# A change to a kernel

A Trainium2 kernel in raw Bass. Each change is traced through the code before it is run; then its result is given, and at the end why.

## The inputs

From the reference program:

~~~python
D_MODEL = 1024
BATCH = 1
SEQ = 256
DEPTH = 1
D_MIX = D_MODEL
GLA_HEADS = 4
GLA_DV = (D_MIX // 2) // GLA_HEADS
GLA_DK = GLA_DV // 2
GLA_LOWRANK = 16
GLA_TAU = 16.0
GLA_CHUNK = 16
ATT_HEADS = 8
ATT_HD = (D_MIX - GLA_HEADS * GLA_DV) // ATT_HEADS
DILATIONS = ((128, 1), (512, 4), (2048, 16))
ATT_BLOCK = 128
N_GROUPS = 4
EXPERTS_PER_GROUP = 8
N_EXPERTS = N_GROUPS * EXPERTS_PER_GROUP
TOP_K = 2
D_FF_EXPERT = 512
MOE_BLOCK = 128
EPS = 1e-6
GLA_QK = GLA_HEADS * GLA_DK
GLA_V = GLA_HEADS * GLA_DV
ATT_W = ATT_HEADS * ATT_HD
IN_SIZES = (GLA_QK, GLA_QK, GLA_V, GLA_V, GLA_LOWRANK, ATT_W, ATT_W, ATT_W)
IN_SPLITS = tuple(sum(IN_SIZES[:i + 1]) for i in range(len(IN_SIZES) - 1))
IN_COLS = sum(IN_SIZES)
CTX_LEN = 256
GRID_W = 64
CHUNK = 64
HG_DK = 128
HG_HEADS = D_MODEL // HG_DK
HG_DV = D_MODEL // HG_HEADS
HG_FDIM = HG_HEADS * HG_DK
HG_VDIM = HG_HEADS * HG_DV
ML_HEADS = 4
ML_DV = D_MODEL // ML_HEADS
ML_DK = ML_DV // 2
ML_QKDIM = ML_HEADS * ML_DK
def setup_inputs(seed=0):
    out = dict(first_inputs(seed))
    for name, value in second_inputs(seed + 1).items():
        if name != "x":
            out[name + "_2"] = value
    return out
def setup_inputs(seed=0):
    import zlib
    import numpy as np
    out = dict(_drawn_inputs(seed))
    spreads = {}
    factors = {'router_group_b': 6.566,
     'router_expert_b': 3.429,
     'ctx_2': 2.771,
     'b_ada_2': 2.693,
     'norm1_g_2': 8.0,
     'norm2_g_2': 11.787,
     'hg_lb_logits_2': 6.852,
     'hg_norm_g_2': 8.0,
     'ml_conv_b_2': 64.0,
     'ml_norm_g_2': 44.694,
     'b_group_2': 20.003,
     'b_router_2': 46.504,
     'final_norm_g_2': 7.995,
     'ml_conv_w_2': 6.702}
    for name, (base, spread) in spreads.items():
        noise = np.random.default_rng([zlib.crc32(name.encode()), seed]).standard_normal(out[name].shape)
        drawn = base * np.exp(spread * noise) if base else spread * noise
        out[name] = jnp.asarray(drawn.astype(out[name].dtype))
    for name, factor in factors.items():
        out[name] = (out[name] * factor).astype(out[name].dtype)
    return out
~~~

## The kernel

This version passes the check below. Parts that the changes do not touch are left out, as marked.

~~~python
from contextlib import ExitStack, contextmanager
import concourse.bass as bass
from concourse import mybir
ALU = mybir.AluOpType
ACT = mybir.ActivationFunctionType
AX_X = mybir.AxisListType.X
F32 = mybir.dt.float32
I32 = mybir.dt.int32
U8 = mybir.dt.uint8
P = 128
D = 1024
T = 256
TT = T // P
KD = D // P
# ... lines 15 to 23 left out
NE, NG, EPG = 32, 4, 8
FF = 512
KF = FF // P
SLOTS = 32
MAXBLK = 2 * T // SLOTS + NE
class Chain:
    def __init__(self, sem):
        self.sem, self.n = sem, 0
# ... lines 32 to 38 left out
def phase(nc, tag):
    sems = []
    with ExitStack() as st:
        def sb(name, shape, dt=F32):
            return st.enter_context(nc.sbuf_tensor(tag + name, shape, dt))
        def sem(name):
            sems.append(nc.alloc_semaphore(tag + name))
            return sems[-1]
        yield st, sb, sem
    nc.clear_and_free_semaphores(sems)
    nc.all_engine_barrier()
def setup(nc, stack):
# ... lines 51 to 54 left out
    c.ring = sb("weight_ring", [P, 6, KD * FF])
    c.h = sb("residual", [P, TT, D])
    c.ident = sb("ident", [P, P])
    c.ones = sb("ones", [P, P])
    c.neg_half = sb("neg_half", [P, 16])
# ... lines 60 to 70 left out
    c.ps = stack.enter_context(nc.psum_tensor("ps", [P, 8, BANK], F32))
    c.vch = Chain(stack.enter_context(nc.semaphore("vector_steps")))
# ... lines 73 to 102 left out
def piece(c, slot, n=FF, k=KD):
    return c.ring[:, slot, 0:k * n].rearrange("p (k n) -> p k n", k=k)
def load_one(c, sp, sems, u, which, W, e=None, third=None):
    e = bass.ds(u, 1) if e is None else e
    slot = 3 * u + which
    if which == 2:
        src = W[2][0, e].rearrange("o (p k) f -> p o (k f)", k=KF)
    else:
        src = W[which][0, e].rearrange("o (p k) f -> p o (k f)", k=KD)
    dst = c.ring[:, slot, :] if u < 2 else third[:, which, :]
    sp.dma_start(dst.rearrange("p (o n) -> p o n", o=1), src).then_inc(sems[slot], 16)
def load_cols(c, sp, sems, slot, w, a):
    sp.dma_start(piece(c, slot), w[0, :, a:a + 512].rearrange("(k p) n -> p k n", p=P)).then_inc(sems[slot], 16)
def row_view(ap, a, b, parts=P):
    return ap[0:1, a:b].to_broadcast([parts, b - a])
PT_GROUPS = [(it, jt, half) for it in range(TT) for jt in range(it + 1) for half in range(2)]
def mixer1(c, t, mod):
    nc, ps, h = c.nc, c.ps, c.h
    with phase(nc, "m1_") as (st, sb, sem):
# ... lines 122 to 127 left out
        stat = sb("stat", [P, 2, 16])
# ... lines 129 to 147 left out
        add = sb("add", [P, TT, T])
# ... lines 149 to 173 left out
        s_sq, s_stat, s_rstd, s_n = sem("squares"), sem("stat"), sem("rstd"), sem("normed")
# ... lines 175 to 209 left out
        def _(sp):
# ... lines 211 to 223 left out
            W = [t[x] for x in ("expert_w1", "expert_w3", "expert_w2")]
            for x in read_order[NX - 6:]:
                sp.wait_ge(*read(x))
                load_one(c, sp, c.s_e1, slots[x] // 3, slots[x] % 3, W)
        @block.gpsimd
        def _(pool):
            link = lambda ins: c.pch(pool, ins)
            pool.memset(c.neg_half[:], -0.5).then_inc(s_zero, 1)
# ... lines 232 to 238 left out
            pool.memset(c.ones[:], 1.0).then_inc(s_iota, 1)
            pool.wait_ge(s_stat, 1)
            pool.wait_ge(s_zero, 1)
            pool.tensor_tensor(stat[:, 1, 0:TT], stat[:, 0, 0:TT], c.neg_half[:, 0:TT], ALU.pow).then_inc(s_rstd, 1)
# ... lines 243 to 246 left out
            pool.dma_start(gn[:], row_view(t["gla_norm_g"], 0, GDV)).then_inc(s_gn, 16)
# ... lines 248 to 252 left out
            pool.tensor_tensor(stat[:, 1, 0:8], stat[:, 0, 0:8], c.neg_half[:, 0:8], ALU.pow).then_inc(s_orstd, 1)
        @block.tensor
        def _(pe):
# ... lines 256 to 290 left out
            def scores(it, heads, bank):
                w = (it + 1) * P
                for a in heads:
                    r = slice((a % 2) * 64, (a % 2) * 64 + 64)
# ... lines 295 to 298 left out
            def p_transposes(g):
                it, jt, half = PT_GROUPS[g]
# ... lines 301 to 305 left out
                for q in range(4):
                    last = pe.transpose(ps[:, g % 4, q * P:(q + 1) * P], src[:, half * 4 + q, jt * P:(jt + 1) * P], c.ident[:])
# ... lines 308 to 322 left out
            def level(l):
# ... lines 324 to 330 left out
                for hh in range(2):
                    for tile in range(TT if l < NLV else 1):
                        for par in range(2):
                            r = slice(par * 64, par * 64 + 64)
# ... lines 335 to 344 left out
            def mod_piece(i):
                pe.wait_ge(*has_come(ADA + i))
                if i == 0:
# ... lines 348 to 350 left out
                    pe.matmul(ps[:, 6, 0:4 * KD], brow[:], each[:].rearrange("k q i r -> k (q i r)"), start=True, stop=False, skip_group_check=True)
                w = piece(c, slots[ADA + i])
                for k in range(KD):
                    j = k % 4
                    last = pe.matmul(ps[32 * j:32 * j + 32, 7, :], mcs[:, k, 32 - 2 * i:64 - 2 * i], w[:, k, :],
                                     start=(i == 0 and k < 4), stop=(i == NP_ - 1 and k >= 4), skip_group_check=True)
                last.then_inc(s_mpart, 1)
            def mod_total():
                pe.wait_ge(s_mptk, 1)
                for q in range(4):
                    last = pe.matmul(ps[:, 6, q * KD:(q + 1) * KD], mpart[:, q * P:(q + 1) * P], pick[:, 0:KD],
                                     start=False, stop=(q == 3), skip_group_check=True)
# ... lines 363 to 416 left out
            def merge(tt, half, ks):
                for k in ks:
                    last = pe.matmul(ps[:, 4 + 2 * half + tt, :], nT[:, k, tt * P:(tt + 1) * P], piece(c, slots[WO + half])[:, k, :],
                                     start=(k == 4), stop=(k == 3))
                return last
            for half in range(2):
                pe.wait_ge(*has_come(WO + half))
# ... lines 424 to 434 left out
            for tt in range(TT):
                pe.wait_ge(s_cT, tt + 1)
                for half in range(2):
                    merge(tt, half, range(4)).then_inc(s_mix, 1)
        @block.scalar
        def _(act):
# ... lines 441 to 449 left out
            act.activation(junk, h[:, 1, :], ACT.Square, accum_out=stat[:, 0, 1:2]).then_inc(s_sq, 1)
            act.wait_ge(s_rstd, 1)
            act.activation(n[:, 1, :], h[:, 1, :], ACT.Copy, scale=stat[:, 1, 1:2]).then_inc(s_n, 1)
# ... lines 453 to 499 left out
            for g, (it, jt, half) in enumerate(PT_GROUPS):
                act.wait_ge(s_PT, g + 1)
                hs = slice(half * 4, half * 4 + 4)
# ... lines 503 to 534 left out
        def _(dve):
# ... lines 536 to 540 left out
            dve.tensor_tensor_reduce(sq[:], h[:, 0, :], h[:, 0, :], 1.0, 0.0, ALU.mult, ALU.add, stat[:, 0, 0:1]).then_inc(s_sq, 1)
            dve.wait_ge(s_sq, 2)
            dve.tensor_scalar(stat[:, 0, 0:TT], stat[:, 0, 0:TT], 1.0 / D, EPS, ALU.mult, ALU.add).then_inc(s_stat, 1)
            dve.wait_ge(s_rstd, 1)
            dve.tensor_scalar(n[:, 0, :], h[:, 0, :], stat[:, 1, 0:1], None, ALU.mult).then_inc(s_n, 1)
# ... lines 546 to 582 left out
            def take_s1(half):
                dve.wait_ge(s_S, half + 2)
                for par in range(2):
                    a = 4 * half + par
                    ins = dve.tensor_tensor(S1[:, a:a + 3:2, :], ps[:, (2, 0)[half] + par, :].rearrange("p (q n) -> p q n", q=2),
# ... lines 588 to 613 left out
            for i in range(2):
                link(dve.tensor_tensor_scan(G[:, i, :], c.ones[:, 0:1].to_broadcast([P, T]), zT[:, i, :],
# ... lines 616 to 649 left out
            for i2 in range(TT):
# ... lines 651 to 653 left out
                link(dve.tensor_reduce(stat[:, 0, i2 * 4:i2 * 4 + 4], sq[:, 0:512].rearrange("p (a n) -> p a n", a=4), AX_X, ALU.add))
            dve.tensor_scalar(stat[:, 0, 0:8], stat[:, 0, 0:8], 1.0 / GDV, EPS, ALU.mult, ALU.add).then_inc(s_ostat, 1)
            dve.wait_ge(s_orstd, 1)
            dve.wait_ge(s_gn, 16)
            for i2 in range(TT):
                o = n[:, i2, 0:512].rearrange("p (a n) -> p a n", a=4)
                link(dve.tensor_tensor(o, o, stat[:, 1, i2 * 4:i2 * 4 + 4][:, :, None].to_broadcast([P, 4, P]), ALU.mult))
                link(dve.tensor_tensor(o, o, gn[:, None, :].to_broadcast([P, 4, P]), ALU.mult))
                dve.tensor_tensor(n[:, i2, 0:512], n[:, i2, 0:512], gr[:, i2, :], ALU.mult).then_inc(s_cat, 1)
            for tt in range(TT):
                for half in range(2):
                    dve.wait_ge(s_mix, 2 * tt + half + 1)
                    link(dve.tensor_tensor(h[:, tt, half * 512:half * 512 + 512], h[:, tt, half * 512:half * 512 + 512],
                                           ps[:, 4 + 2 * half + tt, :], ALU.add))
O_HQ, O_HF, O_HV, O_HG = 0, 1024, 3072, 4096
O_MQ, O_MV, O_MI, O_MG, O_P11, O_P12 = 5120, 6144, 7168, 7184, 8208, 9232
def context(c, t, sb, sem, nT, sq, wide):
    ps = c.ps
# ... lines 672 to 697 left out
    half = sb("ctx_w", [P, 2, KD * 256])
# ... lines 699 to 715 left out
    stat = sb("ctx_stat", [P, 2, TT])
# ... lines 717 to 726 left out
    s_sq, s_rs, s_gm, s_xn = sem("ctx_squares"), sem("ctx_rstd"), sem("ctx_gain"), sem("ctx_normed")
# ... lines 728 to 732 left out
    def sp_group(sp, g):
        a = cols[g]
        sp.dma_start(half[:, g % 2, :].rearrange("p (k n) -> p k n", k=KD),
# ... lines 736 to 751 left out
    def pool_start(pool):
        pool.wait_ge(c.s_small, SMALL)
        pool.tensor_scalar(mcol[:, 1, :], c.modc[:, 1, KD:2 * KD], 1.0, None, ALU.add).then_inc(s_gm, 1)
        pool.wait_ge(s_gm, 1)
        pool.tensor_tensor(mcol[:, 0, :], c.gain2[:, 0, :], mcol[:, 1, :], ALU.mult).then_inc(s_gm, 1)
        pool.wait_ge(s_sq, 2)
        pool.tensor_scalar(stat[:, 0, :], stat[:, 0, :], 1.0 / D, EPS, ALU.mult, ALU.add).then_inc(s_rs, 1)
        pool.wait_ge(s_rs, 1)
        pool.tensor_tensor(stat[:, 1, :], stat[:, 0, :], c.neg_half[:, 0:TT], ALU.pow).then_inc(s_rs, 1)
    def act_squares(act):
        act.wait_ge(s_x, 16)
        for tt in range(TT):
            act.activation(wideF, xc[:, tt, :], ACT.Square, accum_out=stat[:, 0, tt:tt + 1]).then_inc(s_sq, 1)
            if tt == 0:
                act.wait_ge(s_sq, 1)
    def act_scale(act):
        act.wait_ge(s_rs, 2)
        for tt in range(TT):
            act.activation(xc[:, tt, :], xc[:, tt, :], ACT.Copy, scale=stat[:, 1, tt:tt + 1]).then_inc(s_xn, 1)
# ... lines 771 to 777 left out
    def act_rows(act):
        act.wait_ge(s_gm, 2)
# ... lines 780 to 849 left out
    def pe_main(pe, i):
# ... lines 851 to 854 left out
        w = half[:, g % 2, :].rearrange("p (k n) -> p k n", k=KD)
# ... lines 856 to 858 left out
        for j in range(2):
# ... lines 860 to 865 left out
            if kind in ("mv", "hv"):
                mm = pe.matmul(o, c.ones[0:1, :], brow[:, g % 2, :], start=False, stop=True)
# ... lines 868 to 922 left out
        link = lambda ins: c.vch(dve, ins)
        link(dve.memset(Vm[:, :, MDV:VW], 1.0))
        dve.memset(Xc, 0.0).then_inc(s_pad, 1)
    def dve_step(dve, i):
        link = lambda ins: c.vch(dve, ins)
# ... lines 928 to 937 left out
        if i == 2:
            dve.wait_ge(s_ln, 1)
            link(dve.tensor_tensor(LF, LF, az, ALU.subtract))
            one = c.ones[0:MH, 0:1].to_broadcast([MH, T])
# ... lines 942 to 973 left out
        if i in at_step and groups[at_step[i]][0] in ("mk", "hf"):
# ... lines 975 to 988 left out
            else:
# ... lines 990 to 993 left out
                for j in range(2):
# ... lines 995 to 997 left out
                    link(dve.tensor_tensor_scan(fs, fs, c.ones[:, 0:1].to_broadcast([P, T]), 1.0, ALU.mult, ALU.mult))
# ... lines 999 to 1007 left out
def moe(c, t, w, last):
    nc, ps, h = c.nc, c.ps, c.h
    with phase(nc, w["tag"]) as (st, sb, sem):
        NR = NG + NE
        STATIC = NE - 2
        SETS = w["sets"]
        TURNS = STATIC // SETS
        mod = w.get("mod")
        gain, shift = c.egain, c.eshift
        if mod is not None:
# ... lines 1018 to 1022 left out
        stat = sb("stat", [P, 2, 4])
# ... lines 1024 to 1026 left out
        rb = sb("rb", [P, NR])
        gl = sb("group_logits", [P, TT, NG])
        el = sb("expert_logits", [P, TT, NE])
        tri = sb("tri", [P, P])
# ... lines 1031 to 1036 left out
        ghot = sb("ghot", [P, TT, NG])
        gtmp = sb("gtmp", [P, TT, NG])
# ... lines 1039 to 1041 left out
        both = sb("both", [P, TT, NE])
# ... lines 1043 to 1048 left out
        nblk = sb("nblk", [P, NE])
        nblk_i = sb("nblk_i", [P, NE], I32)
        cum = sb("cum", [P, NE])
        base = sb("base", [P, NE])
        cmp = sb("cmp", [1, MAXBLK - NE, NE])
        eid = sb("eid", [1, MAXBLK - NE])
        eid_i = sb("eid_i", [1, MAXBLK], I32)
        npair = sb("npair", [1, 1])
        npair_i = sb("npair_i", [1, 1], I32)
        wide = sb("wide", [P, 8, P])
        srow = sb("srow", [P, 2, T])
        wrow = sb("wrow", [P, 2, T])
        sp_ = sb("slot_of_partition", [P, 1])
        Gt = sb("Gt", [P, TT, SLOTS])
        Gtmp = sb("Gtmp", [P, TT, SLOTS])
        GwT = sb("GwT", [P, T])
        Gw2 = sb("Gw2", [P, T])
        xg = sb("xg", [P, KD, SLOTS])
        xT = sb("xT", [P, KD, SLOTS])
        act_g = sb("act_g", [P, P])
        g = sb("g", [P, KF, 32])
        gT = sb("gT", [P, KF, 32])
# ... lines 1071 to 1077 stand in the diff
        s_hot, s_pos, s_slot, s_rows, s_rtk = (sem(x) for x in ("hot", "pos_done", "slots", "rows_done", "rows_taken"))
        parts = sq[:, 0:T]
        s_table, s_pad, s_part, s_ptk = sem("block_table"), sem("router_padded"), sem("logit_parts"), sem("parts_taken")
        sems = w["sems"]
        s_w1, s_w3, s_w2 = (sems[x::3] for x in range(3))
        s_half = [sem(f"second_half_in{j}") for j in range(4)]
        third = sb("third_set", [P, 3, KD * FF]) if SETS == 3 else None
        s_up, s_gather, s_comb, s_xm, s_down = (sem(x) for x in (
            "up_done", "gather_done", "combine_done", "x_scaled", "down_done"))
        s_silu, s_xg, s_y = sem("silu_done"), sem("x_transposed"), sem("y_taken")
        s_g, s_gT, s_Gt, s_xT, s_Gw = (sem(x) for x in ("g_ready", "gT_ready", "Gt_ready", "xT_ready", "Gw_ready"))
        s_vo = sem("vector_order")
        s_sum, s_end = sem("end_squares"), sem("end_rows")
        s_out = sem("out_done")
        VO = 5 if x is None else 6
        W = [t[w[x]] for x in ("w1", "w3", "w2")]
        acc = lambda tt, a, b: ps[:, a:b, tt * 256:(tt + 1) * 256]
        def count(eng):
            eng.wait_ge(s_table, 1)
            return eng.value_load(npair_i[0:1, 0:1], min_val=1, max_val=(MAXBLK - STATIC) // 2)
        block = st.enter_context(nc.Block())
        @block.sync
# ... lines 1100 to 1117 stand in the diff
                    sp.dma_start(gate_m[32 * m:32 * m + 32, :], row_view(mod, at, at + 256, 32)).then_inc(s_gm, 16)
            for which in w["late"]:
                load_one(c, sp, sems, 1, which, W)
# ... lines 1121 to 1128 stand in the diff
                sp.wait_ge(s_up, done)
                for half in range(2):
                    cs = slice(half * KD * FF // 2, (half + 1) * KD * FF // 2)
                    for which in range(2):
                        sp.dma_start(c.ring[:, 3 * u + which, cs].rearrange("p (o n) -> p o n", o=1),
                                     W[which][0, e].rearrange("o (p k) f -> p o (k f)", k=KD)[:, :, cs]).then_inc((sems[3 * u + which], s_half[2 * u + which])[half], 16)
                sp.wait_ge(s_down, done)
                load_one(c, sp, sems, u, 2, W, e)
            pairs = count(sp)
            er = sp.alloc_register(w["tag"] + "expert")
            def expert_of(i):
                sp.load(er, eid_i[0:1, bass.ds(i, 1)])
                return bass.ds(sp.snap(er), 1)
            with sp.Fori(0, pairs) as q:
                for u in range(2):
                    load_last(u, expert_of(2 * q + (STATIC + u)), 2 * q + (STATIC + u - 1))
            if last:
                o = t["out"].rearrange("b (t p) d -> p (b t) d", p=P)
                for tt in range(TT):
                    sp.wait_ge(s_end, tt + 1)
                    sp.dma_start(o[:, tt, :], n[:, tt, :]).then_inc(s_out, 16)
                sp.wait_ge(s_out, 16 * TT)
            else:
                sp.wait_ge(s_up, 2 * pairs + STATIC)
                for p in (0, 1, 3):
                    m2_load(c, sp, t, p)
                sp.wait_ge(s_down, 2 * pairs + STATIC)
                m2_load(c, sp, t, 2)
        @block.gpsimd
        def _(pool):
# ... lines 1159 to 1172 stand in the diff
            pool.tensor_tensor(stat[:, 1, 0:TT], stat[:, 0, 0:TT], c.neg_half[:, 0:TT], ALU.pow).then_inc(s_rstd, 1)
        @block.tensor
        def _(pe):
            pe.wait_ge(s_n, 2)
            for b in range(4):
                for q in range(4):
# ... lines 1179 to 1185 stand in the diff
                    pe.wait_ge((s_nTa, s_nTd)[(k // 2) % 2], k // 4 + 1)
                j = k % 2
                mm = pe.matmul(ps[RW * j:RW * j + RW, 4, 0:T], rw[:, k, :], nT[:, k, :], start=(k < 2), stop=(k >= KD - 2))
            mm.then_inc(s_part, 1)
            pe.wait_ge(s_g, 1)
            for tt in range(TT):
                mm = pe.matmul(ps[:, 5, tt * RW:(tt + 1) * RW], parts[:, tt * P:(tt + 1) * P], halves, start=True, stop=True)
            mm.then_inc(s_lg, 1)
            def residual():
                for m in range(4):
                    mm = pe.matmul(ps[:, m, :].rearrange("p (t n) -> p t n", t=TT), c.ident[:], h[:, :, m * 256:(m + 1) * 256],
                              start=True, stop=False, skip_group_check=True)
                mm.then_inc(s_comb, 1)
            if x is not None:
# ... lines 1200 to 1210 stand in the diff
                        mm = pe.matmul(ps[32 * j:32 * j + 32, 5, 0:256], Gt[:, tt, :], n[:, tt, j * 256:(j + 1) * 256],
                                       start=(tt == 0), stop=(tt == TT - 1))
                mm.then_inc(s_gather, 1)
            def combine():
                for tt in range(TT):
                    for m in range(4):
                        r = slice(32 * m, 32 * m + 32)
                        mm = pe.matmul(ps[:, m, tt * 256:(tt + 1) * 256], GwT[r, tt * P:(tt + 1) * P], y[r, :],
                                       start=False, stop=False, skip_group_check=True)
                mm.then_inc(s_comb, 1)
            pe.wait_ge(s_Gt, 1)
            gather()
            def expert(i, q, u):
                here = c.ring[:, 3 * u:3 * u + 3, :] if u < 2 else third[:]
                w13 = here[:, 0:2, :].rearrange("p w (k f) -> p w k f", k=KD)
                w2 = here[:, 2, :].rearrange("p (k f) -> p k f", k=KF)
                known = isinstance(i, int)
                pe.wait_ge(s_xT, i + 1)
                pe.wait_ge(s_g, i + 1)
                for k in range(KD):
# ... lines 1231 to 1236 stand in the diff
                            pe.wait_ge(s_w3[u], 16 * q + (16 * TURNS + 16))
                        else:
                            pe.wait_ge(s_half[2 * u], 16 * q + 16)
                            pe.wait_ge(s_half[2 * u + 1], 16 * q + 16)
                    for j in range(4):
# ... lines 1242 to 1247 stand in the diff
                    if x is not None:
                        x.pe_taken(pe)
                    residual()
                elif x is not None and known:
                    x.pe_early(pe, i)
                pe.wait_ge(s_Gt, i + 2)
                pe.wait_ge(s_y, i + 1)
                gather()
                if not first:
                    pe.wait_ge(s_Gw, i + 1)
                    combine()
                    if x is not None and known and not second:
                        x.pe_main(pe, i)
                pe.wait_ge(s_gT, i + 1)
                pe.wait_ge(s_xg, i + 2)
                pe.wait_ge(s_w2[u], 16 * q + 16 if known else 16 * q + (16 * TURNS + 16))
                for j in range(KF):
                    for m in range(4):
                        mm = pe.matmul(ps[32 * m:32 * m + 32, 5, 0:256], gT[:, j, :],
                                       w2[:, j, m * 256:(m + 1) * 256], start=(j == 0), stop=(j == KF - 1))
# ... lines 1268 to 1273 left out
                if x is not None and second:
# ... lines 1275 to 1278 left out
            for i in range(STATIC):
                expert(i, i // SETS, i % SETS)
            pairs = count(pe)
            with pe.Fori(0, pairs) as q:
                for u in range(2):
                    expert(2 * q + (STATIC + u), q, u)
            pe.wait_ge(s_Gw, 2 * pairs + (STATIC + 1))
            pe.wait_ge(s_y, 2 * pairs + (STATIC + 1))
            combine()
        @block.scalar
        def _(act):
            junk = nT[:, 0:4].rearrange("p k n -> p (k n)")
            act.activation(junk, h[:, 1, :], ACT.Square, accum_out=stat[:, 0, 1:2]).then_inc(s_sq, 1)
            act.wait_ge(s_rstd, 1)
            act.activation(n[:, 1, :], h[:, 1, :], ACT.Copy, scale=stat[:, 1, 1:2]).then_inc(s_n, 1)
            act.wait_ge(c.s_gain, w["gains"])
            for b in (0, 2):
                act.wait_ge(s_tr, b + 1)
                for k in (2 * b, 2 * b + 1):
                    src = ps[:, b, (k % 2) * T:(k % 2 + 1) * T]
                    if mod is None:
# ... lines 1300 to 1303 left out
            if x is not None:
# ... lines 1305 to 1308 left out
            if x is not None:
# ... lines 1310 to 1312 left out
            gated = ACT.Silu if x is None else ACT.Sigmoid
            act.activation(act_g[:], c.ones[:], gated).then_inc(s_y, 1)
            def expert(i):
                known = isinstance(i, int)
                act.wait_ge(s_up, i + 1)
# ... lines 1318 to 1320 left out
                if x is not None and known:
# ... lines 1322 to 1326 left out
                second = known and i == 1
                if x is not None and second:
                    take_y()
                    x.act_gates(act)
                if x is not None and known:
                    x.act_main(act, i)
                if mod is None and not second:
                    take_y()
            for i in range(STATIC):
                expert(i)
            pairs = count(act)
            with act.Fori(0, pairs) as q:
                for u in range(2):
                    expert(2 * q + (STATIC + u))
            act.wait_ge(s_comb, 2 * pairs + (STATIC + 1))
            for tt in range(TT):
                act.activation(nT[:, 4 * tt:4 * tt + 3, :], acc(tt, 0, 3), ACT.Square, accum_out=part[:, tt, 0:1]).then_inc(s_sum, 1)
            if not last:
                for tt in range(TT):
                    act.wait_ge(s_end, tt + 1)
                    act.activation(n[:, tt, :], h[:, tt, :], ACT.Square, accum_out=c.hsq[:, tt:tt + 1]).then_inc(s_out, 1)
        @block.vector
        def _(dve):
            link = lambda ins: c.vch(dve, ins)
            dve.tensor_tensor_reduce(sq[:], h[:, 0, :], h[:, 0, :], 1.0, 0.0, ALU.mult, ALU.add, stat[:, 0, 0:1]).then_inc(s_sq, 1)
            dve.wait_ge(s_sq, 2)
            dve.tensor_scalar(stat[:, 0, 0:TT], stat[:, 0, 0:TT], 1.0 / D, EPS, ALU.mult, ALU.add).then_inc(s_stat, 1)
            dve.wait_ge(s_rstd, 1)
            dve.tensor_scalar(n[:, 0, :], h[:, 0, :], stat[:, 1, 0:1], None, ALU.mult).then_inc(s_n, 1)
            dve.wait_ge(c.s_gain, w["gains"])
            for b in (1, 3):
                dve.wait_ge(s_tr, b + 1)
                for k in (2 * b, 2 * b + 1):
                    src = ps[:, b, (k % 2) * T:(k % 2 + 1) * T]
                    if mod is None:
                        ins = dve.tensor_scalar(nT[:, k, :], src, gain[:, 0, k:k + 1], None, ALU.mult)
# ... lines 1363 to 1369 stand in the diff
                dve.transpose(xg[:], ps[:, 5, 0:256].rearrange("p (s k) -> p k s", k=KD)).then_inc(s_xg, 1)
                dve.wait_ge(s_xg, j + 1)
                if mod is None:
                    dve.tensor_tensor(xT[:], xg[:], by_k(gain), ALU.mult).then_inc(s_xT, 1)
                else:
                    dve.tensor_tensor(xT[:], xg[:], by_k(gain), ALU.mult).then_inc(s_xm, 1)
                    dve.wait_ge(s_xm, j + 1)
                    dve.tensor_tensor(xT[:], xT[:], by_k(shift), ALU.add).then_inc(s_xT, 1)
            dve.wait_ge(s_part, 1)
            dve.tensor_copy(parts, ps[:, 4, 0:T]).then_inc(s_g, 1)
            dve.wait_ge(s_lg, 1)
            logits = ps[:, 5, 0:TT * RW].rearrange("p (t n) -> p t n", t=TT)
            dve.tensor_tensor(gl[:], logits[:, :, 0:NG], rb[:, None, 0:NG].to_broadcast([P, TT, NG]), ALU.add).then_inc(s_lgtk, 1)
            dve.tensor_tensor(el[:], logits[:, :, NE:RW], rb[:, None, NG:NR].to_broadcast([P, TT, NE]), ALU.add).then_inc(s_lgtk, 1)
            dve.wait_ge(s_lgtk, 2)
            dve.wait_ge(s_iota, 1)
            wide_of = lambda x, m: x[:, :, None].to_broadcast([P, TT, m])
            row_of = lambda x, m: x[:, None, 0:m].to_broadcast([P, TT, m])
            def first_max(vals, m, vmax, tmp, idx, onehot):
                link(dve.tensor_reduce(vmax, vals, AX_X, ALU.max))
                link(dve.tensor_tensor(tmp, vals, wide_of(vmax, m), ALU.is_lt))
                link(dve.scalar_tensor_tensor(tmp, tmp, 1000.0, row_of(ie, m), ALU.mult, ALU.add))
                link(dve.tensor_reduce(idx, tmp, AX_X, ALU.min))
                link(dve.tensor_tensor(onehot, row_of(ie, m), wide_of(idx, m), ALU.is_equal))
            first_max(gl[:], NG, gm[:], gtmp[:], gidx[:], ghot[:])
            dve.tensor_tensor(gtmp[:], gl[:], wide_of(gm, NG), ALU.subtract).then_inc(s_gd, 1)
            link(dve.tensor_scalar(ghot[:], ghot[:], 1.0, 1e30, ALU.subtract, ALU.mult))
            by_group = lambda v: v[:].rearrange("p t (g e) -> p (t g) e", g=NG)
            link(dve.tensor_tensor(by_group(em), by_group(el), ghot[:].rearrange("p t g -> p (t g)")[:, :, None].to_broadcast([P, TT * NG, EPG]), ALU.add))
            first_max(em[:], NE, topv[:, 0, :], etmp[:], topi[:], hot[:, 0])
            link(dve.scalar_tensor_tensor(em[:], hot[:, 0], -3e30, em[:], ALU.mult, ALU.add))
            first_max(em[:], NE, topv[:, 1, :], etmp[:], topi[:], hot[:, 1])
            dve.tensor_tensor(both[:], hot[:, 0], hot[:, 1], ALU.add).then_inc(s_hot, 1)
            dve.tensor_tensor(gate[:, 0, :], topv[:, 1, :], topv[:, 0, :], ALU.subtract).then_inc(s_vd, 1)
            dve.wait_ge(s_ge, 1)
            link(dve.tensor_reduce(gprob[:], gtmp[:], AX_X, ALU.add))
            link(dve.tensor_scalar(ip_i[:], ip_i[:], SLOTS - 1, None, ALU.bitwise_and))
            dve.wait_ge(s_pos, 1)
            link(dve.tensor_copy(pos[:], ps[:, 4, 0:2 * NE].rearrange("p (t e) -> p t e", t=TT)))
# ... lines 1409 to 1415 stand in the diff
            link(dve.tensor_tensor_scan(cum[:], c.ones[:, 0:NE], nblk[:], 0.0, ALU.mult, ALU.add))
            link(dve.tensor_tensor(base[:], cum[:], nblk[:], ALU.subtract))
            link(dve.tensor_tensor(base[:], base[:], ie[:], ALU.subtract))
            take_x(0)
            link(dve.tensor_scalar(base[:], base[:], float(SLOTS), float(SLOTS * (NE - 1)), ALU.mult, ALU.add))
            link(dve.tensor_scalar(over[:], pos[:], float(SLOTS), None, ALU.is_ge))
            link(dve.tensor_tensor(over[:], over[:], row_of(base, NE), ALU.mult))
            link(dve.scalar_tensor_tensor(pos[:], row_of(ie, NE), float(SLOTS), pos[:], ALU.mult, ALU.add))
            link(dve.tensor_tensor(pos[:], pos[:], over[:], ALU.add))
            for ch in range(2):
                link(dve.tensor_tensor(etmp[:], hot[:, ch], pos[:], ALU.mult))
                link(dve.tensor_reduce(slot[:, ch, :], etmp[:], AX_X, ALU.add))
            def one_hots(link):
                for tt in range(TT):
                    ins = dve.tensor_scalar(Gtmp[:, tt, :], ie[:], slot[:, 0, tt:tt + 1], None, ALU.is_equal)
                link(ins)
                for tt in range(TT):
                    ins = dve.scalar_tensor_tensor(Gt[:, tt, :], ie[:], slot[:, 1, tt:tt + 1], Gtmp[:, tt, :], ALU.is_equal, ALU.add)
                ins.then_inc(s_Gt, 1)
            dve.wait_ge(s_ve, 1)
# ... lines 1436 to 1446 left out
            link(dve.tensor_scalar(slot[:], slot[:], -float(SLOTS), None, ALU.add))
# ... lines 1448 to 1450 left out
            link(dve.tensor_scalar(slot[:], slot[:], -float(SLOTS), None, ALU.add))
            link(dve.tensor_copy(sp_[:], ip_i[:]))
            def rows():
                dve.wait_ge(s_rows, 1)
                if x is not None:
# ... lines 1456 to 1459 left out
            def block_table():
# ... lines 1461 to 1463 left out
                link(dve.tensor_scalar(eid_i[:, NE:], eid[:], float(NE - 1), None, ALU.min))
                link(dve.tensor_copy(eid_i[:, 0:NE], ie[0:1, :]))
                link(dve.tensor_scalar(npair[:], cum[0:1, NE - 1:NE], float(NE + 1 - STATIC), None, ALU.add))
                link(dve.tensor_copy(npair_i[:], npair[:]))
                dve.tensor_scalar(npair_i[:], npair_i[:], 1, None, ALU.logical_shift_right).then_inc(s_table, 1)
            def expert(i):
# ... lines 1470 to 1473 left out
                if x is not None:
# ... lines 1475 to 1497 left out
                step(VO - 1, dve.tensor_scalar(slot[:], slot[:], -float(SLOTS), None, ALU.add))
                dve.wait_ge(s_Gw, i + 2)
                step(VO, dve.tensor_scalar(sp_[:], sp_[:], float(SLOTS), None, ALU.add))
                if x is not None and isinstance(i, int):
# ... lines 1502 to 1504 left out
                if mod is not None:
                    dve.wait_ge(s_down, i + 1)
                    dve.tensor_tensor(y[:], ps[:, 5, 0:256], gate_m[:], ALU.mult).then_inc(s_y, 1)
            if mod is not None:
                dve.wait_ge(s_gm, 64)
            for i in range(STATIC):
                expert(i)
            pairs = count(dve)
            with dve.Fori(0, pairs) as q:
                for u in range(2):
                    expert(2 * q + (STATIC + u))
            dve.wait_ge(s_comb, 2 * pairs + (STATIC + 1))
# ... lines 1517 to 1521 left out
            link(dve.tensor_reduce(stat[:, 0, 0:TT], part[:], AX_X, ALU.add))
            dve.tensor_scalar(stat[:, 0, 0:TT], stat[:, 0, 0:TT], 1.0 / D, EPS, ALU.mult, ALU.add).then_inc(s_stat, 1)
            dve.wait_ge(s_rstd, 2)
            dve.wait_ge(s_frow, 16)
            by_m = lambda ap: ap.rearrange("p (m n) -> p m n", m=4)
            for tt in range(TT):
                dst = n[:, tt, :] if last else h[:, tt, :]
                dve.scalar_tensor_tensor(by_m(dst), acc(tt, 0, 4), stat[:, 1, tt:tt + 1], by_m(frow[:]), ALU.mult, ALU.mult).then_inc(s_end, 1)
# ... lines 1530 to 1535 left out
def mixer2(c, t, mod):
    nc, ps, h = c.nc, c.ps, c.h
    with phase(nc, "m2_") as (st, sb, sem):
# ... lines 1539 to 1543 left out
        S, C, mctx, lb, oml = c.S, c.C, c.mctx, c.lb, c.oml
# ... lines 1545 to 1548 left out
        FT = sb("FT", [P, 4128 + 2048])
# ... lines 1550 to 1552 left out
        s4, s5 = c.ring[:, 4, :], c.ring[:, 5, :]
# ... lines 1554 to 1565 left out
        gate_in = FT[:, 0:4 * D].rearrange("p (t h n) -> p t h n", t=TT, h=2)[:, :, 1, :]
# ... lines 1567 to 1588 left out
        stat = sb("stat", [P, 2, 16])
# ... lines 1590 to 1594 left out
        tri = sb("tri", [P, 2, P])
# ... lines 1596 to 1600 left out
        s_gm, s_stat, s_rstd, s_n, s_tr, s_nT, s_nTp = (sem(a) for a in ("gain", "stat", "rstd", "normed", "n_tr", "nT", "nT_permuted"))
# ... lines 1602 to 1609 left out
        s_tri, s_kq, s_mbk, s_mx, s_E, s_pt, s_num, s_r, s_cmb = (sem("ml_" + a) for a in (
            "tri", "kq", "M_row", "max_done", "E", "PT", "num", "r", "combined"))
# ... lines 1612 to 1617 left out
        def queries_of(l, x, tile):
# ... lines 1619 to 1621 left out
            return bass.AP(at.tensor, at.offset, [list(at.ap[0])] + [r_ for r_ in runs if r_[1] > 1])
# ... lines 1623 to 1647 left out
        def _(sp):
# ... lines 1649 to 1651 left out
            W = [t[x] for x in ("w_gate_2", "w_up_2", "w_down_2")]
            sp.wait_ge(s_B, 8)
            load_one(c, sp, c.s_e2, 0, 2, W)
            load_one(c, sp, c.s_e2, 1, 0, W)
            sp.wait_ge(s_yt, 8)
            load_one(c, sp, c.s_e2, 1, 1, W)
            sp.wait_ge(s_eg, 1)
            load_one(c, sp, c.s_e2, 1, 2, W)
            sp.wait_ge(s_out, 2)
            load_one(c, sp, c.s_e2, 0, 0, W)
            sp.wait_ge(s_out, 4)
            load_one(c, sp, c.s_e2, 0, 1, W)
        @block.gpsimd
        def _(pool):
            link = lambda ins: c.pch(pool, ins)
            b = t["b_in_2"]
            def bias_row(q):
                a = M2_PIECES[(6, 7, 8, 9, 12, 13, 14, 15)[q]][1]
                pool.dma_start(bv[:, q % 2, :], row_view(b, a, a + 512)).then_inc(s_bv[q % 2], 16)
            pool.tensor_scalar(mcol[:, 1, :], c.modc[:, 0, KD:2 * KD], 1.0, None, ALU.add).then_inc(s_gm, 1)
            pool.wait_ge(s_gm, 1)
            pool.tensor_tensor(mcol[:, 0, :], mcol[:, 0, :], mcol[:, 1, :], ALU.mult).then_inc(s_gm, 1)
            pool.wait_ge(s_stat, 1)
            pool.tensor_tensor(stat[:, 1, 0:TT], stat[:, 0, 0:TT], c.neg_half[:, 0:TT], ALU.pow).then_inc(s_rstd, 1)
            pool.dma_start(hrow, row_view(t["hg_norm_g_2"], 0, D)).then_inc(s_hrow, 16)
            bias_row(0)
            bias_row(1)
            link(pool.memset(tri[:], 1.0))
            pool.affine_select(out=tri[:, 0, :], in_=tri[:, 0, :], compare_op=ALU.is_ge, fill=0.0, base=0,
                               pattern=[[1, P]], channel_multiplier=-1).then_inc(s_tri, 1)
            pool.affine_select(out=tri[:, 1, :], in_=tri[:, 1, :], compare_op=ALU.is_ge, fill=0.0, base=0,
# ... lines 1683 to 1698 left out
            pool.tensor_tensor(stat[:, 1, :], stat[:, 0, :], c.neg_half[:], ALU.pow).then_inc(s_yr, 1)
            pool.wait_ge(s_y, 2)
            pool.dma_start(grow_m, row_view(t["ml_norm_g_2"], 0, D)).then_inc(s_grow, 16)
# ... lines 1702 to 1709 left out
            pool.tensor_tensor(mstat[:, 1, :], mstat[:, 0, :], c.neg_half[:, 0:8], ALU.pow).then_inc(s_ymr, 1)
            pool.dma_start(g1, row_view(mod, 2 * D, 3 * D)).then_inc(s_g1, 16)
# ... lines 1712 to 1717 left out
        def _(pe):
# ... lines 1719 to 1749 left out
            def unit(m):
# ... lines 1751 to 1759 left out
                for q in range(4):
                    x = hg * 4 + q
                    for tile in range(TT):
                        o = ps[:, 2 * (m % 3) + tile, q * P:(q + 1) * P]
                        this, other = slice(tile * P, (tile + 1) * P), slice(P - tile * P, T - tile * P)
# ... lines 1765 to 1803 left out
            for hg in range(2):
                for tile in range(TT):
                    this = slice(tile * P, (tile + 1) * P)
# ... lines 1807 to 1872 left out
            for m, (d, a) in enumerate(munits):
# ... lines 1874 to 1876 left out
                for tile in range(TT):
                    this = slice(tile * P, (tile + 1) * P)
# ... lines 1879 to 1908 left out
            for half in range(2):
                w = arrived(pe, 24 + half)
                for tile in range(TT):
                    for k in range(KD):
                        mm = pe.matmul(ps[:, 4 + 2 * half + tile, :], yT[:, k, tile * P:(tile + 1) * P], w[:, k, :],
# ... lines 1914 to 1916 left out
        def _(act):
            act.wait_ge(s_gm, 2)
# ... lines 1919 to 1942 left out
            for l in range(2, NLV):
                for hg in range(2):
                    act.wait_ge(s_kr, 2 * (l - 2) + hg + 1)
                    hs = slice(hg * 4, hg * 4 + 4)
# ... lines 1947 to 1952 left out
            act.activation(gate, gate_in, ACT.Silu).then_inc(s_silu, 1)
# ... lines 1954 to 2019 left out
        def _(dve):
            link = lambda ins: c.vch(dve, ins)
            dve.tensor_scalar(stat[:, 0, 0:TT], c.hsq[:], 1.0 / D, EPS, ALU.mult, ALU.add).then_inc(s_stat, 1)
            dve.wait_ge(s_rstd, 1)
            for tt in range(TT):
                dve.tensor_scalar(n[:, tt, :], h[:, tt, :], stat[:, 1, tt:tt + 1], None, ALU.mult).then_inc(s_n, 1)
# ... lines 2026 to 2055 left out
            def heads(hg):
                return slice(hg * 4, hg * 4 + 4)
# ... lines 2058 to 2079 left out
            def tokens(j):
# ... lines 2081 to 2084 left out
                cs = slice((q % 2) * 512, (q % 2) * 512 + 512)
                dst = V[:, tile, cs] if j < 4 else gate_in[:, tile, cs]
                dve.tensor_tensor(dst, ps[:, 6 + j % 2, :], bv[:, q % 2, :], ALU.add).then_inc(s_ttk, 1)
                if tile == 1:
                    dve.wait_ge(s_ttk, j + 1)
                    dve.tensor_copy(mark[:], c.ones[:, 0:1]).then_inc(s_bvu, 1)
# ... lines 2091 to 2147 left out
            one = c.ones[0:MH, 0:1].to_broadcast([MH, T])
# ... lines 2149 to 2158 left out
            for hg in range(2):
                for tile in range(TT):
# ... lines 2161 to 2164 left out
                    link(dve.tensor_reduce(stat[:, 0, tile * 8 + hg * 4:tile * 8 + hg * 4 + 4],
                                           sqs.rearrange("p (a n) -> p a n", a=4), AX_X, ALU.add))
            dve.tensor_scalar(stat[:, 0, :], stat[:, 0, :], 1.0 / HDV, EPS, ALU.mult, ALU.add).then_inc(s_ys, 1)
# ... lines 2168 to 2173 left out
            for tile in range(TT):
                yv = y[:, tile, :].rearrange("p (a n) -> p a n", a=HH)
                link(dve.tensor_tensor(yv, yv, stat[:, 1, tile * 8:tile * 8 + 8][:, :, None].to_broadcast([P, HH, HDV]), ALU.mult))
# ... lines 2177 to 2179 left out
            def values(j):
# ... lines 2181 to 2191 left out
                if tile == 1 and q < 2:
                    dve.wait_ge(s_vtk, j + 1)
                    dve.tensor_copy(mark[:], c.ones[:, 0:1]).then_inc(s_bvu, 1)
# ... lines 2195 to 2217 left out
            for m, (d, a) in enumerate(munits):
# ... lines 2219 to 2222 left out
                for tile in range(TT):
                    this = slice(tile * P, (tile + 1) * P)
                    ins = dve.tensor_tensor(e[:, tile, this], e[:, tile, this], tri[:, d, :], ALU.mult)
# ... lines 2226 to 2252 left out
            for tile in range(TT):
                for a in range(MH):
                    hv = slice(a * MDV, (a + 1) * MDV)
# ... lines 2256 to 2274 left out
            for half in range(2):
                cs = slice(half * 512, half * 512 + 512)
                for tile in range(TT):
                    dve.wait_ge(s_out, 2 * half + tile + 1)
                    link(dve.tensor_tensor(hx, ps[:, 4 + 2 * half + tile, :], g1[:, cs], ALU.mult))
                    link(dve.tensor_tensor(h[:, tile, cs], h[:, tile, cs], hx, ALU.add))
EXPERTS_1 = dict(tag="e1_", g="norm2_g", gw="router_group_w", gb="router_group_b", ew="router_expert_w",
                 eb="router_expert_b", w1="expert_w1", w3="expert_w3", w2="expert_w2", fg="final_norm_g")
EXPERTS_2 = dict(tag="e2_", g="norm2_g_2", gw="w_group_2", gb="b_group_2", ew="w_router_2",
                 eb="b_router_2", w1="w_gate_2", w3="w_up_2", w2="w_down_2", fg="final_norm_g_2")
def two_blocks(nc, t, mod):
    with ExitStack() as stack:
        c = setup(nc, stack)
        mixer1(c, t, mod)
        with ExitStack() as st:
# ... lines 2290 to 2293 left out
            moe(c, t, dict(EXPERTS_1, sets=2, gains=GAIN, sems=c.s_e1, late=(0, 1), context=True), False)
            mixer2(c, t, mod)
        moe(c, t, dict(EXPERTS_2, sets=3, gains=3 * GAIN, mod=mod[0:1, :], sems=c.s_e2, late=()), True)
# ... lines 2297 to 2318 left out
~~~

## The check

Each version is built for the chip and then run in the instruction-level simulator with its race detector on. The run must end, and the outputs must be finite and agree with the reference within bounds. A version can fail by a data race, a semaphore race, a deadlock, NaN or inf, wrong values, a read of memory that it has not written, or a refusal by the build. The simulator fills memory that was never written with NaN and refuses most reads of bytes that still belong to an earlier tile. The race detector takes semaphore waits and drains, with what follows from them, as order. Queue order serves between TensorE's matmuls and transposes, except in the row-tile case below; on another engine it does not order a compute instruction's write after an earlier compute instruction's read, whatever the distance. It also counts as data races, when nothing orders them, two engines on one PSUM bank and 32-partition quadrant, reads included; two matmuls from different row tiles of one tiling mode into one bank and quadrant; and two Pool instructions in which different Q7 cores both read or both write the same 16 partitions, the cores being counted from each operand's start partition. A wait on an engine's compute instruction covers its earlier compute instructions. Most reads of SBUF or PSUM bytes last written under another tensor's name are refused, padding included.

## Change 1, to the kernel above

~~~diff
--- before.py
+++ after.py
@@ -1071,7 +1071,8 @@
         halves = gT[:, 0:2, :].rearrange("p a n -> p (a n)")
         y = sb("y", [P, 256])
         x = context(c, t, sb, sem, nT, sq, wide) if "context" in w else None
-        s_router, s_frow, s_gm = sem("router_in"), sem("final_row_in"), sem("gate_in")
+        s_router, s_rb, s_frow, s_gm = sem("router_in"), sem("router_bias_in"), sem("final_row_in"), sem("gate_in")
+        s_first, s_uph, s_tot = [sem(f"first_half_in{j}") for j in range(2)], sem("half_up_done"), sem("totals_done")
         s_sq, s_stat, s_rstd, s_n = sem("squares"), sem("stat"), sem("rstd"), sem("normed")
         s_tr, s_nTa, s_nTd, s_lg, s_lgtk = sem("tr"), sem("nT_even"), sem("nT_odd"), sem("lg_done"), sem("lg_taken")
         s_gd, s_ge, s_vd, s_ve, s_iota = (sem(x) for x in ("gdiff", "gexp", "vdiff", "vexp", "iota"))
@@ -1100,18 +1101,26 @@
         def _(sp):
             sp.dma_start(rw[:, :, NE:RW], t[w["ew"]][0].rearrange("(k p) e -> p k e", p=P)).then_inc(s_router, 16)
             sp.dma_start(rw[:, :, 0:NG], t[w["gw"]][0].rearrange("(k p) e -> p k e", p=P)).then_inc(s_router, 16)
-            sp.dma_start(rb[:, 0:NG], row_view(t[w["gb"]], 0, NG)).then_inc(s_router, 16)
-            sp.dma_start(rb[:, NG:NR], row_view(t[w["eb"]], 0, NE)).then_inc(s_router, 16)
             if x is not None:
                 x.sp_start(sp)
             def load_expert(u, e, done):
-                if done is not None:
-                    sp.wait_ge(s_up, done)
-                load_one(c, sp, sems, u, 0, W, e, third)
-                load_one(c, sp, sems, u, 1, W, e, third)
+                if done == 1:
+                    for half in range(2):
+                        sp.wait_ge((s_uph, s_up)[half], 1)
+                        cs = slice(half * KD * FF // 2, (half + 1) * KD * FF // 2)
+                        for which in range(2):
+                            sp.dma_start(c.ring[:, which, cs].rearrange("p (o n) -> p o n", o=1),
+                                         W[which][0, e].rearrange("o (p k) f -> p o (k f)", k=KD)[:, :, cs]).then_inc((s_first, sems)[half][which], 16)
+                else:
+                    if done is not None:
+                        sp.wait_ge(s_up, done)
+                    load_one(c, sp, sems, u, 0, W, e, third)
+                    load_one(c, sp, sems, u, 1, W, e, third)
                 if done is not None:
                     sp.wait_ge(s_down, done)
                 load_one(c, sp, sems, u, 2, W, e, third)
+            for i in range(2, SETS):
+                load_expert(i, bass.ds(i, 1), None)
             if mod is not None:
                 for m in range(4):
                     at = 5 * D + m * 256
@@ -1121,8 +1130,8 @@
             if x is not None:
                 x.sp_late(sp)
             sp.dma_start(frow[:], t[w["fg"]].rearrange("(o d) -> o d", o=1).to_broadcast([P, D])).then_inc(s_frow, 16)
-            for i in range(2, STATIC):
-                load_expert(i % SETS, bass.ds(i, 1), i - SETS + 1 if i >= SETS else None)
+            for i in range(SETS, STATIC):
+                load_expert(i % SETS, bass.ds(i, 1), i - SETS + 1)
                 if x is not None:
                     x.sp_step(sp, i)
             def load_last(u, e, done):
@@ -1159,14 +1168,16 @@
             link = lambda ins: c.pch(pool, ins)
             pool.memset(rw[:, :, NG:NE], 0.0).then_inc(s_pad, 1)
             pool.tensor_tensor(halves, c.ident[:, 0:RW], c.ident[:, RW:P], ALU.add).then_inc(s_pad, 1)
+            pool.wait_ge(s_stat, 1)
+            pool.tensor_tensor(stat[:, 1, 0:TT], stat[:, 0, 0:TT], c.neg_half[:, 0:TT], ALU.pow).then_inc(s_rstd, 1)
+            pool.dma_start(rb[:, 0:NG], row_view(t[w["gb"]], 0, NG)).then_inc(s_rb, 16)
+            pool.dma_start(rb[:, NG:NR], row_view(t[w["eb"]], 0, NE)).then_inc(s_rb, 16)
             link(pool.iota(ie[:], [[1, NE]], base=0, channel_multiplier=0, allow_small_or_imprecise_dtypes=True))
             link(pool.iota(ibx[:], [[1, MAXBLK - NE]], base=0, channel_multiplier=0, allow_small_or_imprecise_dtypes=True))
             link(pool.iota(ip_i[:], [[0, 1]], base=0, channel_multiplier=1))
             link(pool.memset(tri[:], 1.0))
             pool.affine_select(out=tri[:], in_=tri[:], compare_op=ALU.is_gt, fill=0.0, base=0,
                                pattern=[[1, P]], channel_multiplier=-1).then_inc(s_iota, 1)
-            pool.wait_ge(s_stat, 1)
-            pool.tensor_tensor(stat[:, 1, 0:TT], stat[:, 0, 0:TT], c.neg_half[:, 0:TT], ALU.pow).then_inc(s_rstd, 1)
             if x is not None:
                 x.pool_start(pool)
             pool.wait_ge(s_stat, 2)
@@ -1179,7 +1190,7 @@
                     k, tt = 2 * b + q // 2, q % 2
                     mm = pe.transpose(ps[:, b, q * P:(q + 1) * P], n[:, tt, k * P:(k + 1) * P], c.ident[:])
                 mm.then_inc(s_tr, 1)
-            pe.wait_ge(s_router, 64)
+            pe.wait_ge(s_router, 32)
             pe.wait_ge(s_pad, 2)
             for k in range(KD):
                 if k % 2 == 0:
@@ -1200,11 +1211,10 @@
                 x.pe_transposes(pe)
             pe.wait_ge(s_hot, 1)
             pe.wait_ge(s_iota, 1)
-            pe.matmul(ps[:, 4, 0:NE], tri[:], both[:, 0, :], start=True, stop=True)
-            pe.matmul(ps[:, 4, NE:2 * NE], c.ones[:], both[:, 0, :], start=True, stop=False)
-            pe.matmul(ps[:, 4, NE:2 * NE], tri[:], both[:, 1, :], start=False, stop=True)
-            pe.matmul(ps[:, 4, 2 * NE:3 * NE], c.ones[:], both[:, 0, :], start=True, stop=False)
-            pe.matmul(ps[:, 4, 2 * NE:3 * NE], c.ones[:], both[:, 1, :], start=False, stop=True).then_inc(s_pos, 1)
+            pe.matmul(ps[:, 4, 0:2 * NE], tri[:], both[:].rearrange("p t e -> p (t e)"), start=True, stop=False, skip_group_check=True)
+            pe.matmul(ps[:, 4, NE:2 * NE], c.ones[:], both[:, 0, :], start=False, stop=True, skip_group_check=True).then_inc(s_pos, 1)
+            pe.matmul(ps[:, 6, 0:NE], c.ones[:], both[:, 0, :], start=True, stop=False, skip_group_check=True)
+            pe.matmul(ps[:, 6, 0:NE], c.ones[:], both[:, 1, :], start=False, stop=True, skip_group_check=True).then_inc(s_tot, 1)
             def gather():
                 for tt in range(TT):
                     for j in range(4):
@@ -1231,6 +1241,9 @@
                     if known and k == 0:
                         pe.wait_ge(s_w1[u], 16 * q + 16)
                         pe.wait_ge(s_w3[u], 16 * q + 16)
+                        if i == SETS:
+                            pe.wait_ge(s_first[0], 16)
+                            pe.wait_ge(s_first[1], 16)
                     elif not known and k % 4 == 0:
                         if k == 0:
                             pe.wait_ge(s_w1[u], 16 * q + (16 * TURNS + 16))
@@ -1242,6 +1255,8 @@
                         mm = pe.matmul(ps[32 * j:32 * j + 32, 4, 0:256].rearrange("p (w f) -> p w f", w=2),
                                        xT[:, k, :], w13[:, :, k, j * P:(j + 1) * P],
                                        start=(k == 0), stop=(k == KD - 1))
+                    if known and i == 0 and k == KD // 2 - 1:
+                        mm.then_inc(s_uph, 1)
                 mm.then_inc(s_up, 1)
                 first, second = known and i == 0, known and i == 1
                 if first:
@@ -1363,7 +1378,7 @@
                     else:
                         ins = dve.tensor_scalar(nT[:, k, :], src, gain[:, 0, k:k + 1], shift[:, 0, k:k + 1], ALU.mult, ALU.add)
                 ins.then_inc(s_nTd, 1)
-            dve.wait_ge(s_router, 64)
+            dve.wait_ge(s_rb, 32)
             by_k = lambda v: v[:, 1, :, None].to_broadcast([P, KD, SLOTS])
             def take_x(j):
                 dve.wait_ge(s_gather, j + 1)
@@ -1409,7 +1424,8 @@
             for tt in range(TT):
                 ins = dve.tensor_scalar(Gt[:, tt, :], ie[:], pos[:, tt, 0:1], both[:, tt, 0:1], ALU.is_equal, ALU.mult)
             ins.then_inc(s_Gt, 1)
-            link(dve.tensor_scalar(nblk[:], ps[:, 4, 2 * NE:3 * NE], float(SLOTS - 1), float(SLOTS), ALU.add, ALU.max))
+            dve.wait_ge(s_tot, 1)
+            link(dve.tensor_scalar(nblk[:], ps[:, 6, 0:NE], float(SLOTS - 1), float(SLOTS), ALU.add, ALU.max))
             link(dve.tensor_copy(nblk_i[:], nblk[:]))
             link(dve.tensor_scalar(nblk_i[:], nblk_i[:], SLOTS.bit_length() - 1, None, ALU.logical_shift_right))
             link(dve.tensor_scalar(nblk[:], nblk_i[:], 1.0, None, ALU.subtract))
~~~

### Trace

1. Hunks in order.
- H1: new semaphores `s_rb`, `s_first[0..1]`, `s_uph`, `s_tot`.
- H2: the two `rb` loads leave SP; `load_expert` with `done == 1` loads w1/w3 in halves into `c.ring[:, 0:2]`; experts `range(2, SETS)` load earlier.
- H3: the later loop starts at `SETS`.
- H4: on Pool, the `pow` into `stat[:, 1]` moves ahead of the iotas; the `rb` loads follow it on `s_rb`.
- H5: PE waits `s_router` 32.
- H6: position matmuls: two into bank 4, totals into `ps[:, 6, 0:NE]`, `s_tot`.
- H7: PE waits `s_first` at `i == SETS`.
- H8: `s_uph` increments at expert 0, k=3.
- H9: DVE waits `s_rb` 32.
- H10: DVE waits `s_tot` and reads bank 6.

2. Router counts (H2, H5, H9). `s_router` has two DMAs left, both into `rw`, total 32; PE waits 32, the full count. `s_rb` has two DMAs, total 32, and `dve.wait_ge(s_rb, 32)` stands before the reads of `rb` in the `gl` and `el` adds. DVE reads no `rw` in the printed lines. The `rb` sources are the same `row_view` broadcasts, without a cast; `mixer1` issues that form from Pool for `gn`, and a source may repeat under the DMA rules. Both waits are at totals.

3. Pool order (H4). Can Pool now block something that `s_stat` needs? `s_stat` 1 needs `s_sq` 2, from the ACT Square and the DVE `tensor_tensor_reduce`, the first instructions of their engines, with no wait on Pool. `s_iota` comes later but is waited by PE and DVE only after the router logits. Neighbours: `halves` (reads `c.ident`, writes `gT`) precedes the `pow`, which is separated by `wait_ge(s_stat, 1)` and touches `stat` and `neg_half`; the DMAs write `rb`, the iota writes `ie`. No shared bytes. `pool.wait_ge(s_stat, 2)` for the final `pow` remains, and `s_rstd` still counts 1 then 2.

4. Split load (H2, H3). `done = i - SETS + 1`, so `done == 1` means `i == SETS`, `u = 0`, ring slots 0 and 1, matching `c.ring[:, which, cs]`. For e1: i=2; for e2: i=3. `cs` is 0:2048 and 2048:4096; with the layout `(k f)`, f=512, these are k=0..3 and k=4..7. Half 0 waits `s_uph` 1, raised by the last matmul (j=3) of k=3 in expert 0. A wait on that instruction covers the earlier PE matmuls, which are all reads of k=0..3 in `w13`. Do later matmuls of expert 0 read the first half? k=4..7 read `w13[:, :, k, ...]`, elements 2048 and up only. Half 1 waits `s_up` 1, the k=7 matmul. The write-after-read is ordered for both halves. `mm` at k=3 and at k=7 are different instructions, so no matmul carries two increments.

5. Semaphore sums for the split. `(s_first, sems)[half][which]`: half 0 goes to `s_first[0]`, `s_first[1]`; half 1 to `sems[0]` = `s_w1[0]` and `sems[1]` = `s_w3[0]`. Each `sems` entry still gains 16 for this expert. PE at i=SETS has q=1: it waits `s_w1[0]` and `s_w3[0]` at 32, plus both `s_first` at 16, so all four DMAs have landed at k=0. Middle trip, e1 i=10: q=5, waits 96, six loads of 16. Last static trips: e1 TURNS=15 gives 240, e2 TURNS=10 gives 160, and the dynamic waits `16 * TURNS + 16` stay valid. The increment to 32 on `sems[0]` follows `s_up` 1, which follows PE's wait at 16, so no ambiguous increment exists. `s_uph` and `s_first` are raised once per phase.

6. Early load of the third set (H2). SETS=2: `range(2, 2)` is empty. SETS=3: i=2 loads into `third`, `done` None, semaphores `sems[6..8]`, as before but earlier. `third` is first read by PE at expert 2 after waits at 16; no earlier access under that name is printed, and the phase barrier precedes it. Nothing is left unordered here.

7. Position values (H6). `both` is [P, 2, 32]; flattened it is 64 contiguous columns. The first matmul writes tri·both0 into 0:32 and tri·both1 into 32:64 with `start=True`. The Trainium skill, "PSUM — Partial Sum Buffer", states that such a matmul clears the bank's bits, then sets those of its columns, and that a later matmul without the flag adds where bits are set. The second matmul adds ones·both0 onto 32:64: the former sum. Bank 6: `start=True` then accumulate gives the totals. Bank 4 now has no PE write after `s_pos`, until expert 0's up matmuls, so DVE's copy into `pos` meets no PE access; those matmuls wait `s_xT` 1 from `take_x(0)`, after the linked copy. The earlier DVE read `parts` of bank 4 is covered by `s_g`.

8. Bank 6 in e2 (`x` is None). Earlier users lie before the phase barrier; in `moe` the printed lines use banks 0–5 only. DVE reads after `s_tot` 1. The left-out lines 1268–1273 of `expert` may name bank 6; they come after `s_xT` 1, which follows the linked `nblk` read. That order holds.

9. Bank 6 in e1 (`context`). Does the context use bank 6 at the same time? With 0–3 the accumulator, 4 and 5 in use, banks 6 and 7 are the likely context banks. Before the totals, PE runs `x.pe_transposes(pe)`; its target bank and the readers (`act_rows`) are left out. If it writes bank 6 and ACT reads it, the new matmuls need a wait on those reads; the printed waits are `s_hot` and `s_iota` only, neither on ACT. Against that, `x.pe_taken(pe)` is placed directly before `residual()`, which writes banks 0–3; that placement fits context transposes held in banks 0–3 and evacuated by then. The deciding lines (771–849) are left out, so the bank is not established.

10. Context writers after the totals. `x.pe_early` and `x.pe_main` run only for i ≥ 1; both follow `pe.wait_ge(s_xT, i + 1)` with `s_xT` ≥ 1, raised by a DVE instruction after the `nblk` read, which the wait covers. Later PE writes to bank 6 are ordered behind that read.

11. H10 for cycles. `s_tot` needs nothing on PE beyond what `s_pos` needs; DVE raises `s_Gt` before waiting for it, and PE's `gather` follows the totals. No cycle forms.

12. Space and resources. No SBUF growth. Five more semaphores per phase; the e1 total with the context's cannot be formed.

13. Weighing. No printed line shows a fault. The riskiest printed access is the first-half DMA into ring slots 0 and 1 during expert 0, closed by `sp.wait_ge((s_uph, s_up)[half], 1)` and by the `s_first` waits. The open risk is bank 6 against unseen context reads in e1, which would show as a data race. The version is expected to pass.

Verdict before the run: it passes the check (chance of passing: 77 in 100).

### Result

The version passed the check. It also gave the right result on a Trainium2 chip.

## Why change 1 passed

A near version failed with a data race:

~~~text
PsumBankConflict: PSUM bank conflict (core 0): DVE READ(ps) and the earlier PE WRITE(ps) both use PSUM bank 4, partitions 0-31, and nothing orders them: the earlier instruction is PE instruction #503 and engine DVE is only synchronized with PE instructions through #501.
Prior Instruction I-1461 :  PE Matmult out=[dt.float32@ps_set+2112:[[4096, 128], [1, 32]]] in=[dt.float32@e1_both_set+32:[[64, 128], [1, 32]], dt.float32@ones_set:[[128, 128], [1, 128]]] start_tensor_calc=False stop_tensor_calc=True tile_size=(128, 128) tile_position=(0, 0)  update:S[e1_totals_done]++1
[cut]
~~~

From that version to this one:

~~~diff
--- before.py
+++ after.py
@@ -1214,6 +1214,6 @@
             pe.matmul(ps[:, 4, 0:2 * NE], tri[:], both[:].rearrange("p t e -> p (t e)"), start=True, stop=False, skip_group_check=True)
             pe.matmul(ps[:, 4, NE:2 * NE], c.ones[:], both[:, 0, :], start=False, stop=True, skip_group_check=True).then_inc(s_pos, 1)
-            pe.matmul(ps[:, 4, 2 * NE:3 * NE], c.ones[:], both[:, 0, :], start=True, stop=False, skip_group_check=True)
-            pe.matmul(ps[:, 4, 2 * NE:3 * NE], c.ones[:], both[:, 1, :], start=False, stop=True, skip_group_check=True).then_inc(s_tot, 1)
+            pe.matmul(ps[:, 6, 0:NE], c.ones[:], both[:, 0, :], start=True, stop=False, skip_group_check=True)
+            pe.matmul(ps[:, 6, 0:NE], c.ones[:], both[:, 1, :], start=False, stop=True, skip_group_check=True).then_inc(s_tot, 1)
             def gather():
                 for tt in range(TT):
@@ -1426,5 +1426,5 @@
             ins.then_inc(s_Gt, 1)
             dve.wait_ge(s_tot, 1)
-            link(dve.tensor_scalar(nblk[:], ps[:, 4, 2 * NE:3 * NE], float(SLOTS - 1), float(SLOTS), ALU.add, ALU.max))
+            link(dve.tensor_scalar(nblk[:], ps[:, 6, 0:NE], float(SLOTS - 1), float(SLOTS), ALU.add, ALU.max))
             link(dve.tensor_copy(nblk_i[:], nblk[:]))
             link(dve.tensor_scalar(nblk_i[:], nblk_i[:], SLOTS.bit_length() - 1, None, ALU.logical_shift_right))
~~~

The easiest place to break was the split of the old `s_pos` signal in two. `s_pos` now rises on the second position matmul, and DVE starts `tensor_copy(pos[:], ps[:, 4, 0:2 * NE]...)` on that wait alone, while PE goes straight on to the two totals matmuls. It holds because those write `ps[:, 6, 0:NE]`, another bank, read by DVE only after `dve.wait_ge(s_tot, 1)`. In the earlier passing kernel the totals sat in bank 4, protected by `s_pos` being attached to the last of all five matmuls.

The near version kept the totals in `ps[:, 4, 2 * NE:3 * NE]`. The message names that write: I-1461, PE #503, output `ps_set+2112` (4 × 512 + 64), incrementing `e1_totals_done`, while DVE was synchronized only through #501, two PE instructions back, the `s_pos` matmul. The message is cut before the DVE read; in the code, the only DVE read of bank 4 between `dve.wait_ge(s_pos, 1)` and `dve.wait_ge(s_tot, 1)` is the `pos` copy.

The deciding rule: two engines must not touch one PSUM bank and 32-partition quadrant unordered, even on disjoint columns (0:64 against 64:96). The message applies it, and the Trainium skill, "PSUM — Partial Sum Buffer", states that trn2 raises an error and colliding readers mostly get wrong data. The near version on a chip: not run.

The trace in hindsight. Step 7 decided it: with the totals in bank 6, bank 4 has no PE write between `s_pos` and the matmuls behind `s_xT` 1. Steps 8, 9 and 12 rested on left-out lines, and step 9 guessed the context's banks from where `x.pe_taken(pe)` stands. The run settles those doubts: no conflict on bank 6 in either phase, and the five new semaphores fit. It does not show which banks the context uses. Step 13 ranked the half load of the ring as the riskiest access; the near version's run shows the risk in bank 4.

To carry over. When a semaphore increment moves from the last matmul of a run to an earlier one so that a reader can start sooner, check that the matmuls left after it write a different PSUM bank or quadrant from the one being read. Disjoint columns of the same bank and quadrant do not suffice.
